# A change to a kernel

A Trainium2 kernel in Tile. Each change is traced through the code before it is run; then its result is given, and at the end why.

## The inputs

From the reference program:

~~~python
D_MODEL = 1024
BATCH = 1
SEQ = 512
DEPTH = 2
GRID_W = 64
Q_BLOCK = 128
ROPE_THETA = 10000.0
EPS = 1e-6
GQA_HEADS = 8
GQA_KV_HEADS = 2
GQA_GROUP = GQA_HEADS // GQA_KV_HEADS
GQA_HEAD_DIM = 64
GQA_WIDTH = GQA_HEADS * GQA_HEAD_DIM
GQA_KV_WIDTH = GQA_KV_HEADS * GQA_HEAD_DIM
MLA_HEADS = 8
MLA_Q_RANK = 256
MLA_KV_RANK = 128
MLA_NOPE_DIM = 64
MLA_ROPE_DIM = 32
MLA_V_DIM = 64
MLA_QK_DIM = MLA_NOPE_DIM + MLA_ROPE_DIM
MLA_WIDTH = MLA_HEADS * MLA_V_DIM
MIX_WIDTH = GQA_WIDTH + MLA_WIDTH
IN_SIZES = (GQA_WIDTH, GQA_KV_WIDTH, GQA_KV_WIDTH, MLA_Q_RANK, MLA_KV_RANK + MLA_ROPE_DIM)
IN_WIDTH = sum(IN_SIZES)
IN_OFFSETS = tuple(int(v) for v in np.cumsum(IN_SIZES)[:-1])
MEM_TOKENS = 256
MEM_HEADS = 4
MEM_HEAD_DIM = 128
MEM_WIDTH = MEM_HEADS * MEM_HEAD_DIM
N_EXPERTS = 16
EXPERT_FF = 512
EC_CAPACITY_FACTOR = 2
kernel_name = "hybrid_gqa_mla_memxattn_ecmoe_encoder"
_drawn_inputs = setup_inputs
def setup_inputs(seed: int = 0) -> dict:
    key = jax.random.key(seed)
    ks = iter(jax.random.split(key, 32))
    L = DEPTH
    def w(shape, fan_in):
        return jax.random.normal(next(ks), shape, jnp.float32) * fan_in ** -0.5
    def gain(shape):
        return 1.0 + 0.02 * jax.random.normal(next(ks), shape, jnp.float32)
    return {
        "x": jax.random.normal(next(ks), (BATCH, SEQ, D_MODEL), jnp.float32),
        "mem": jax.random.normal(next(ks), (BATCH, MEM_TOKENS, D_MODEL), jnp.float32),
        "ln_mix": gain((L, D_MODEL)),
        "w_in": w((L, D_MODEL, IN_WIDTH), D_MODEL),
        "gqa_q_norm": gain((L, GQA_HEAD_DIM)),
        "gqa_k_norm": gain((L, GQA_HEAD_DIM)),
        "mla_q_norm": gain((L, MLA_Q_RANK)),
        "mla_kv_norm": gain((L, MLA_KV_RANK)),
        "w_q_b": w((L, MLA_Q_RANK, MLA_HEADS * MLA_QK_DIM), MLA_Q_RANK),
        "w_kv_b": w((L, MLA_KV_RANK, MLA_HEADS * (MLA_NOPE_DIM + MLA_V_DIM)), MLA_KV_RANK),
        "out_norm_gqa": gain((L, GQA_WIDTH)),
        "out_norm_mla": gain((L, MLA_WIDTH)),
        "w_o": w((L, MIX_WIDTH, D_MODEL), MIX_WIDTH),
        "ln_mem": gain((L, D_MODEL)),
        "ln_mem_kv": gain((L, D_MODEL)),
        "w_mem_q": w((L, D_MODEL, MEM_WIDTH), D_MODEL),
        "w_mem_kv": w((L, D_MODEL, 2 * MEM_WIDTH), D_MODEL),
        "w_mem_o": w((L, MEM_WIDTH, D_MODEL), MEM_WIDTH),
        "ln_ffn": gain((L, D_MODEL)),
        "w_router": w((L, D_MODEL, N_EXPERTS), D_MODEL),
        "w_gate": w((L, N_EXPERTS, D_MODEL, EXPERT_FF), D_MODEL),
        "w_up": w((L, N_EXPERTS, D_MODEL, EXPERT_FF), D_MODEL),
        "w_down": w((L, N_EXPERTS, EXPERT_FF, D_MODEL), EXPERT_FF),
        "ln_final": gain((D_MODEL,)),
    }
def setup_inputs(seed=0):
    import zlib
    import numpy as np
    out = dict(_drawn_inputs(seed))
    spreads = {}
    factors = {'gqa_q_norm': 4.102,
     'gqa_k_norm': 3.811,
     'mla_q_norm': 3.646,
     'out_norm_gqa': 3.047,
     'out_norm_mla': 3.247,
     'ln_mem': 8.0,
     'ln_mem_kv': 8.0,
     'ln_ffn': 3.802,
     'ln_final': 2.922}
    for name, (base, spread) in spreads.items():
        noise = np.random.default_rng([zlib.crc32(name.encode()), seed]).standard_normal(out[name].shape)
        drawn = base * np.exp(spread * noise) if base else spread * noise
        out[name] = __import__('jax').numpy.asarray(drawn.astype(out[name].dtype))
    for name, factor in factors.items():
        out[name] = (out[name] * factor).astype(out[name].dtype)
    return out
~~~

## The kernel

This version passes the check below. Parts that the changes do not touch are left out, as marked.

~~~python
from contextlib import ExitStack
import numpy as np
import concourse.bass as bass
import concourse.tile as tile
from concourse import mybir
from concourse._compat import with_exitstack
F32 = mybir.dt.float32
F32R = mybir.dt.float32r
AF = mybir.ActivationFunctionType
ALU = mybir.AluOpType
AX = mybir.AxisListType
PSUM = bass.MemoryType.PSUM
P = 128
D = 1024
S = 512
L = 2
NB = S // P
ND = D // P
EPS = 1e-6
NE = 16
CAP = 64
FF = 512
EW_KEEP = 2
EW_A = 21
EW_B = 8
NK0 = 1
AFTER = 11
WARM_FROM = (8, 4)
WARM = 3
WARM_T = (1, 3)
XA = (2, 4)
MT = 6
MEM_EARLY = [0, 0, 2, 2]
OUT_EARLY = 3
KEEP_A = 2
KEEP_B = 1
RT = 3
MN = 7
MS = 10
FL_A = 1
P_BUFS = 5
B4 = 11
LA = 4
FO_SPLIT = 4
W_PRIO = 20
PT_M, PT_U, PT_N = 4, (1,), 64
POOL_M, POOL_U, POOL_N = 2, (1,), 64
EVAC_A = [(0, 1), (0, 3), (1, 1), (1, 3)]
EVAC = [(0, 1), (0, 3), (1, 1), (1, 3)]
EARLY = [(2, 2), (3, 0), (3, 2)]
@with_exitstack
def kernel_body(ctx: ExitStack, tc: tile.TileContext, a: dict, out: bass.AP):
    nc = tc.nc
    const = ctx.enter_context(tc.tile_pool(name="const", bufs=1))
    ew = ctx.enter_context(tc.tile_pool(name="ew", bufs=EW_KEEP))
    kt = ctx.enter_context(tc.tile_pool(name="kt", bufs=1))
    ps = ctx.enter_context(tc.tile_pool(name="ps", bufs=8, space=PSUM))
    uid = [0]
    def nm(s):
        uid[0] += 1
        return f"{s}_{uid[0]}"
    def bank():
        return ps.tile([P, 512], F32, tag="ps", name=nm("ps"))
    x = const.tile([P, NB, D], F32, name="x")
    ident = const.tile([P, P], F32, name="ident")
    nc.scalar.dma_start(ident, a["ident"])
    gains = const.tile([P, L, 43], F32, name="gains")
    nc.scalar.dma_start(gains, a["gains"])
    xd = a["x"].rearrange("(b p) d -> p b d", p=P)
    def load_x(i):
        nc.sync.dma_start(x[:, :, i * 256:i * 256 + 256], xd[:, :, i * 256:i * 256 + 256])
    mhalf = const.tile([P, 16], F32, name="mhalf")
    nc.gpsimd.memset(mhalf, -0.5)
    ones = const.tile([P, 1], F32, name="ones")
    nc.gpsimd.memset(ones, 1.0)
    iota = const.tile([P, CAP], F32, name="iota")
    fold = const.tile([P, NE], F32, name="fold")
    ident_r = const.tile([P, P], F32R, name="ident_r")
    def late_constants():
        nc.sync.dma_start(iota, a["iota"])
        nc.sync.dma_start(fold, a["fold"])
        nc.vector.tensor_copy(ident_r, ident)
    G_MIX, G_MEM, G_MKV, G_FFN, G_CQ, G_CKV, G_OG, G_OM = 0, 8, 16, 24, 32, 34, 35, 39
    def gain(l, base, i):
        return gains[:, l, base + i:base + i + 1]
    def rstd(pool, ss, n, width, tag="rs", eps=EPS):
        v = pool.tile([P, n], F32, tag=tag + "v", name=nm("var"), bufs=2)
        nc.vector.tensor_scalar(v, ss, 1.0 / width, eps, op0=ALU.mult, op1=ALU.add)
        r = pool.tile([P, n], F32, tag=tag, name=nm("rstd"), bufs=2)
        nc.gpsimd.tensor_tensor(out=r, in0=v, in1=mhalf[:, :n], op=ALU.pow)
        return r
    def split(dst_hi, dst_lo, src, scale=1.0):
        if isinstance(scale, float) and scale == 1.0:
            i = nc.scalar.copy(dst_hi, src)
            nc.vector.tensor_tensor(out=dst_lo, in0=src, in1=dst_hi.bitcast(F32), op=ALU.subtract)
        else:
            i = nc.scalar.activation(dst_hi, src, AF.Copy, scale=scale)
            nc.vector.scalar_tensor_tensor(out=dst_lo, in0=src, scalar=scale, in1=dst_hi.bitcast(F32),
                                           op0=ALU.mult, op1=ALU.subtract)
        return i
    class Weights:
        def __init__(self, pool, chunks):
            self.pool, self.chunks, self.made, self.dma, self.i = pool, chunks, [], [], 0
        def make(self, ahead):
            while len(self.made) < min(self.i + ahead, len(self.chunks)):
                src, nk, n = self.chunks[len(self.made)]
                raw = self.pool.tile([P, 2, 512], F32, tag="raw", name=nm("raw"), bufs=3)
                hi = self.pool.tile([P, 2, 512], F32R, tag="whi", name=nm("whi"), bufs=2)
                lo = self.pool.tile([P, 2, 512], F32R, tag="wlo", name=nm("wlo"), bufs=2)
                self.dma.append(nc.sync.dma_start(raw[:, :nk, :n], src))
                with tc.high_priority(offset=W_PRIO):
                    split(hi[:, :nk, :n], lo[:, :nk, :n], raw[:, :nk, :n])
                self.made.append((hi, lo))
        def get(self):
            self.make(2)
            self.i += 1
            return self.made[self.i - 1]
    def mm3(o, lh, ll, rh, rl, start, stop):
        nc.tensor.matmul(o, lh, rh, start=start, stop=False)
        nc.tensor.matmul(o, ll, rh, start=False, stop=False)
        nc.tensor.matmul(o, lh, rl, start=False, stop=stop)
    def square_sum(pool, junk, ss, src, n, scale=1.0):
        j = pool.tile([P, 512], mybir.dt.bfloat16, tag="junk", name=nm("junk"), bufs=1) if junk is None else junk
        nc.scalar.activation(j[:, :n], src, AF.Square, scale=scale, accum_out=ss)
    class Norm:
        def __init__(self, src):
            self.src = src
            self.ss = const.tile([P, NB, 2], F32, tag="nss", name=nm("nss"), bufs=3)
            self.v = const.tile([P, NB], F32, tag="nv", name=nm("nv"), bufs=3)
            self.r = const.tile([P, NB], F32, tag="nr", name=nm("nr"), bufs=3)
        def half(self, b, n, pool, junk=None):
            square_sum(pool, junk, self.ss[:, b, n:n + 1], self.src(b)[:, n * 512:(n + 1) * 512], 512)
        def rstd(self, b):
            ss, v = self.ss[:, b, :], self.v[:, b:b + 1]
            nc.vector.tensor_scalar(v, ss[:, 0:1], 1.0 / D, EPS, op0=ALU.mult, op1=ALU.add)
            nc.vector.scalar_tensor_tensor(out=v, in0=ss[:, 1:2], scalar=1.0 / D, in1=v, op0=ALU.mult, op1=ALU.add)
            nc.gpsimd.tensor_tensor(out=self.r[:, b:b + 1], in0=v, in1=mhalf[:, :1], op=ALU.pow)
            return self.r[:, b:b + 1]
        def apply(self, b, dst):
            nc.vector.tensor_scalar(dst, self.src(b), self.rstd(b), None, op0=ALU.mult)
    def x_norm():
        return Norm(lambda b: x[:, b, :])
    def softmax_exp(pool, s, n, groups=1, scale=None):
        m = pool.tile([P, groups], F32, tag="smm", name=nm("smm"), bufs=6)
        nc.vector.tensor_reduce(out=m, in_=s.rearrange("p (g n) -> p g n", g=groups), axis=AX.X, op=ALU.max, negate=True)
        if scale is not None:
            nc.vector.tensor_scalar(m, m, scale, None, op0=ALU.mult)
        p = pool.tile([P, 512], F32, tag="P", name=nm("P"), bufs=P_BUFS)
        z = pool.tile([P, groups], F32, tag="smz", name=nm("smz"), bufs=6)
        for g in range(groups):
            nc.scalar.activation(p[:, g * n:(g + 1) * n], s[:, g * n:(g + 1) * n], AF.Exp,
                                 bias=m[:, g:g + 1], scale=1.0 if scale is None else scale,
                                 accum_out=z[:, g:g + 1])
        return p, z
    def softmax_div(pool, p, z, n, groups=1, pool_engine=False):
        rz = pool.tile([P, groups], F32, tag="smr", name=nm("smr"), bufs=6)
        nc.vector.reciprocal(out=rz, in_=z)
        if pool_engine:
            nc.gpsimd.tensor_tensor(out=p, in0=p, in1=rz.broadcast_to([P, n]), op=ALU.mult)
            return
        for g in range(groups):
            pg = p[:, g * n:(g + 1) * n]
            nc.vector.tensor_scalar(pg, pg, rz[:, g:g + 1], None, op0=ALU.mult)
    ahead = {}
    ks2 = [[2 * i, 2 * i + 1] for i in range(4)]
    for l in range(L):
        core_s, mix_s = ExitStack(), ExitStack()
        cp = core_s.enter_context(tc.tile_pool(name=f"core{l}", bufs=1, reuse_waits="tile"))
        ap = mix_s.enter_context(tc.tile_pool(name=f"mix{l}", bufs=1, reuse_waits="tile"))
        def b4(shape, dt, n):
            return cp.tile(shape, dt, tag="b4", name=nm(n), bufs=B4)
        chunks = []
        for w, n in (("w_in_a", 384), ("w_in_b", 384), ("w_in_c", 416)):
            chunks += [(a[w][l, i], 2, n) for i in range(4)]
        chunks += [(a["w_q_b"][l, g], 2, 384) for g in range(2)]
        for g in range(2):
            chunks += [(a["w_o"][l, g, n, i], 2, 512) for n in range(2) for i in range(2)]
        for w in ("w_mem_k", "w_mem_v", "w_mem_q")[l:]:
            chunks += [(a[w][l, i], 2, 512) for i in range(4)]
        chunks += [(a["w_mem_o"][l, n, i], 2, 512) for n in range(2) for i in range(2)]
        W = Weights(cp, chunks)
        def gemm_tok(his, los, ks, n, post=()):
            acc = [bank() for _ in range(NB)]
            nk = sum(len(k) for k in ks)
            for ci, kk in enumerate(ks):
                wh, wl = W.get()
                for b in range(NB):
                    bs = slice(b * P, (b + 1) * P)
                    for j, k in enumerate(kk):
                        mm3(acc[b][:, :n], his[k][:, bs], los[k][:, bs], wh[:, j, :n], wl[:, j, :n], k == 0, k == nk - 1)
                    if (ci, b) in post:
                        post[ci, b]()
            return acc
        def transposed(xn, nblk, base, kper, also=None, lazy=False):
            his, los = [], []
            def more():
                th = b4([P, kper, nblk * P], F32R, "hTh")
                tl = b4([P, kper, nblk * P], F32R, "hTl")
                for i in range(kper):
                    d = len(his)
                    pt = bank()
                    for b in range(nblk):
                        nc.tensor.transpose(pt[:, b * P:(b + 1) * P], xn(b)[:, d * P:(d + 1) * P], ident)
                    split(th[:, i, :], tl[:, i, :], pt[:, :nblk * P], gain(l, base, d))
                    if also is not None:
                        also(d, pt[:, :nblk * P])
                    his.append(th[:, i, :])
                    los.append(tl[:, i, :])
            if lazy:
                return his, los, more
            while len(his) < ND:
                more()
            return his, los
        def x_transposed(base, lazy=False):
            return transposed(lambda b: x[:, b, :], NB, base, 2, lazy=lazy)
        his, los, more = x_transposed(G_MIX, lazy=True)
        for i in range(2):
            if l == 0:
                load_x(i)
            W.make(i + 1)
        if l == 0:
            load_x(2)
            load_x(3)
        for i in range(XA[l]):
            more()
        mix_norm, ev = x_norm(), ap.tile([P, NB], F32, tag="ev", name=nm("ev"))
        def mix_rstd():
            for b in range(NB):
                for n in range(2):
                    mix_norm.half(b, n, cp)
                mix_norm.rstd(b)
            nc.vector.tensor_scalar(ev, mix_norm.v, EPS, None, op0=ALU.mult)
        tabs = {}
        qkg = ap.tile([P, 128], F32, tag="qkg", name=nm("qkg"))
        rope_m = ap.tile([P, 2, NB, 32], F32, tag="rope_m", name=nm("rope_m"))
        def rope_tables():
            if l == 0:
                late_constants()
            nc.sync.dma_start(qkg, a["qkg"][:, l])
            nc.sync.dma_start(rope_m, a["rope_m"])
            rope_g = ap.tile([P, 2, NB, 64], F32, tag="rope", name=nm("rope_g"))
            nc.sync.dma_start(rope_g, a["rope_g"])
            for nme, goff, sc in (("q", 0, 0.125), ("k", 64, 1.0)):
                g1 = ap.tile([P, 64], F32, tag="g1" + nme, name=nm("g1"))
                nc.gpsimd.tensor_scalar(g1, qkg[:, goff:goff + 64], sc, None, op0=ALU.mult)
                tcos = ap.tile([P, NB, 64], F32, tag="tc" + nme, name=nm("tc"))
                tsin = ap.tile([P, NB, 64], F32, tag="ts" + nme, name=nm("ts"))
                nc.gpsimd.tensor_tensor(out=tcos, in0=rope_g[:, 0], in1=g1.unsqueeze(1).broadcast_to([P, NB, 64]),
                                        op=ALU.mult)
                for hf in range(2):
# ... lines 251 to 255 left out
        qk = ap.tile([P, NB, 768], F32, tag="u12", name=nm("qk"))
        vg = ap.tile([P, NB, 128], F32, tag="vg", name=nm("vg"))
        cq = ap.tile([P, NB, 416], F32, tag="cq", name=nm("cq"))
        def rope_heads(pt, b, dst, nh, tab):
            w = nh * 64
            pt = pt[:, :w]
            j = ap.tile([P, 384], F32, tag="rsq", name=nm("rsq"))
            nc.scalar.square(j[:, :w], pt)
            ss = ap.tile([P, 8], F32, tag="rss", name=nm("rss"), bufs=2)
# ... lines 265 to 269 left out
            t1 = ap.tile([P, 384], F32, tag="rt1", name=nm("rt1"), bufs=RT)
            t1v = t1[:, :w].rearrange("p (h d) -> p h d", d=64)
            nc.vector.tensor_tensor(out=t1v, in0=pv, in1=tcos[:, b:b + 1, :].broadcast_to([P, nh, 64]), op=ALU.mult)
            t2 = ap.tile([P, 384], F32, tag="rt2", name=nm("rt2"), bufs=2)
# ... lines 274 to 280 left out
            def scale():
                for d in dst:
                    nc.vector.tensor_tensor(out=d, in0=t1v, in1=r.unsqueeze(2).broadcast_to([P, nh, 64]), op=ALU.mult)
            late.append(scale)
        late = []
        def flush(keep):
            while len(late) > keep:
                late.pop(0)()
        def q_cols(b, h0, nh):
            return [qk[:, b, h0 * 64:(h0 + nh) * 64].rearrange("p (h d) -> p h d", d=64)]
# ... lines 291 to 293 left out
        def evac_a(b):
            kc = qk[:, b, 512:768].rearrange("p (h r d) -> p h r d", h=2, r=2)
            rope_heads(acc_a[b][:, 0:128], b, [kc[:, :, r, :] for r in range(2)], 2, tabs["k"])
            rope_heads(acc_a[b][:, 256:384], b, q_cols(b, 0, 2), 2, tabs["q"])
            flush(KEEP_A)
            nc.scalar.activation(vg[:, b, :], acc_a[b][:, 128:256], AF.Copy, scale=mix_norm.r[:, b:b + 1])
# ... lines 300 to 304 left out
        def evac_b(b):
            rope_heads(acc_b[b], b, q_cols(b, 2, 6), 6, tabs["q"])
            flush(KEEP_B if b < NB - 1 else 0)
        class Unit:
            pass
        def stage_a(u):
            u.p, u.z = softmax_exp(cp, u.pair.score(u.r, u.qb), S)
        def stage_a2(u):
            softmax_div(cp, u.p, u.z, S, pool_engine=u.i % POOL_M in POOL_U and u.i < POOL_N)
        def stage_b(u):
            if u.w % 4 == 0:
                u.pair.pt = [b4([P, NB, 256], F32, "PT") for _ in range(2)]
            u.pt = u.pair.pt
            pt = bank()
            for tb in range(NB):
                nc.tensor.transpose(pt[:, tb * P:(tb + 1) * P], u.p[:, tb * P:(tb + 1) * P], ident)
            qs = slice(u.qb % 2 * P, u.qb % 2 * P + P)
            copy = nc.vector.tensor_copy if u.i % PT_M in PT_U and u.i < PT_N else nc.scalar.copy
            copy(u.pt[u.r][:, :, qs], pt.rearrange("p (t q) -> p t q", t=NB))
# ... lines 324 to 336 left out
        class Group:
            def __init__(self, gbase, norm=None):
                self.gbase, self.norm, self.h, self.l, self.sq = gbase, norm, [], [], None
            def add(self, o):
                t = b4([P, 2, S], F32R, "oT")
                split(t[:, 0, :], t[:, 1, :], o, gain(l, self.gbase, len(self.h)))
                self.h.append(t[:, 0, :])
                self.l.append(t[:, 1, :])
                s2 = ap.tile([P, S], F32, tag="osq", name=nm("osq"), bufs=2)
                nc.scalar.square(s2, o)
                if self.sq is None:
                    self.sq = s2
                else:
                    nc.gpsimd.tensor_tensor(out=self.sq, in0=self.sq, in1=s2, op=ALU.add)
# ... lines 351 to 369 left out
            def pieces(self):
                return [lambda n=n, b=b: self.block(n, b) for n in range(2) for b in range(NB)]
# ... lines 372 to 378 left out
        def prep_kk():
            kk = ap.tile([P, 2, 2, S], F32R, tag="k8", name=nm("kk"), bufs=2)
            st["kk"] = kk
            for h in range(2):
                pk = bank()
                for b in range(NB):
                    nc.tensor.transpose(pk[:, b * P:(b + 1) * P], qk[:, b, 512 + h * P:512 + h * P + P], ident)
                split(kk[:, h, 0, :], kk[:, h, 1, :], pk)
        def prep_q(hp):
            pq = bank()
            for b in range(NB):
                nc.tensor.transpose(pq[:, b * P:(b + 1) * P], qk[:, b, hp * P:(hp + 1) * P], ident)
            t = ap.tile([P, 2, S], F32R, tag="qm4", name=nm("qs"), bufs=4)
            for r in range(2):
                split(t[r * 64:r * 64 + 64, r, :], t[64 - r * 64:128 - r * 64, r, :], pq[r * 64:r * 64 + 64, :])
            st["q", hp] = t
        def pair_g(hp):
            pr = Pair()
            t, kk, kvh = st["q", hp], st["kk"], hp // 2
            def score(r, qb):
                s = bank()
                for i in range(2):
                    nc.tensor.matmul(s, t[:, r, qb * P:(qb + 1) * P], kk[:, kvh, i, :], start=i == 0, stop=i == 1)
                return s
            pr.score, pr.v, pr.grp = score, (lambda r, tb: vg[:, tb, kvh * 64:kvh * 64 + 64]), grp_g
            return pr
        def kr_rows():
            km = ap.tile([P, 2, 2, S], F32R, tag="k8", name=nm("km"), bufs=2)
            pt = bank()
            for b in range(NB):
                nc.tensor.transpose(pt[:96, b * P:(b + 1) * P], cq[:, b, 320:416], ident)
            for i in range(2):
                split(km[64:96, i, 0, :], km[64:96, i, 1, :], pt[64:96, :])
            st.setdefault("km", []).append(km)
# ... lines 413 to 428 left out
        def mla_q(g, b):
            if g == 0 and b == 0:
                st["qm"] = ap.tile([P, NB, 8, 96], F32, tag="u12", name=nm("qm"))
# ... lines 432 to 443 left out
            t1 = ap.tile([P, 4, 32], F32, tag="mt1", name=nm("mt1"), bufs=2)
            t2 = ap.tile([P, 4, 32], F32, tag="mt2", name=nm("mt2"), bufs=2)
# ... lines 446 to 451 left out
        def mla_kv_load():
            st["kvraw"] = b4([P, 2, 512], F32, "kvraw")
            nc.sync.dma_start(st["kvraw"], a["w_kv_b"][l])
        def mla_kv():
            wkh = b4([P, 2, 512], F32R, "wk")
            wvh = b4([P, 2, 512], F32R, "wv")
            raw = st["kvraw"]
            split(wkh[:, 0, :], wkh[:, 1, :], raw[:, 0, :])
            split(wvh[:, 0, :], wvh[:, 1, :], raw[:, 1, :])
            st["wkh"], st["wvh"] = wkh, wvh
            st["vm"] = ap.tile([P, NB, 512], F32, tag="vm", name=nm("vm"))
        def mla_v(b):
            acc = bank()
            bs = slice(b * P, (b + 1) * P)
            ckvT, wvh, vm = st["ckvT"], st["wvh"], st["vm"]
            mm3(acc, ckvT[:, 0, bs], ckvT[:, 1, bs], wvh[:, 0, :], wvh[:, 1, :], True, True)
            nc.scalar.copy(vm[:, b, :], acc)
        def prep_mk(hp):
            km, wkh, ckvT = st["km"][hp % 2], st["wkh"], st["ckvT"]
            pk = bank()
            hs = slice(hp * P, hp * P + P)
            mm3(pk, wkh[:, 0, hs], wkh[:, 1, hs], ckvT[:, 0, :], ckvT[:, 1, :], True, True)
            for i in range(2):
                split(km[0:64, i, 0, :], km[0:64, i, 1, :], pk[i * 64:i * 64 + 64, :])
        def prep_mq(h):
            qm = st["qm"]
            pq = bank()
            for b in range(NB):
                nc.tensor.transpose(pq[:96, b * P:(b + 1) * P], qm[:, b, h, :], ident)
            t = ap.tile([P, 2, S], F32R, tag="qm4", name=nm("qmT"), bufs=4)
            split(t[:96, 0, :], t[:96, 1, :], pq[:96, :], msc)
            st["qm", h] = t
        def pair_m(hp):
            pr = Pair()
            ts = [st["qm", 2 * hp + r] for r in range(2)]
            km, vm = st["km"][hp % 2], st["vm"]
            def score(r, qb):
                s = bank()
                bs = slice(qb * P, (qb + 1) * P)
                mm3(s, ts[r][:96, 0, bs], ts[r][:96, 1, bs], km[:96, r, 0, :], km[:96, r, 1, :], True, True)
                return s
            pr.score, pr.grp = score, grp_m
            pr.v = lambda r, tb: vm[:, tb, (2 * hp + r) * 64:(2 * hp + r) * 64 + 64]
            return pr
        hooks = {}
        def at(i, f):
            hooks.setdefault(i, []).append(f)
# ... lines 499 to 517 left out
        def mem_prelude():
            mn = [b4([P, D], F32, "mn") for _ in range(2)]
            norm = Norm(lambda b: mn[b])
            for b in range(2):
                nc.sync.dma_start(mn[b], a["mem"][:, b, :])
            for b in range(2):
                for n in range(2):
                    norm.half(b, n, cp)
                norm.apply(b, mn[b])
            mem_in["n"] = mn
        class Stream:
            def __init__(self, makers, hooks):
                self.makers, self.hooks, self.units, self.t = makers, hooks, [], 0
                self.n = 8 * len(makers)
# ... lines 532 to 550 left out
            def finish(self):
                last = max(self.n + LA, max(self.hooks))
                while self.t <= last:
                    self.step()
        stream = Stream([lambda hp=hp: pair_g(hp) for hp in range(4)] + [lambda hp=hp: pair_m(hp) for hp in range(4)],
                        hooks)
        post = {cb: lambda b=b: evac_b(b) for b, cb in enumerate(EVAC)}
        for cb in EARLY:
            post[cb] = stream.step
        acc = gemm_tok(his, los, ks2, 416, post=post)
        css = ap.tile([P, 2, NB], F32, tag="css", name=nm("css"))
# ... lines 562 to 564 left out
        def mla_sums(b):
            for i, sl in enumerate((slice(0, 256), slice(256, 384))):
                j = ap.tile([P, 256], F32, tag="cjunk", name=nm("cjunk"))
                c = cq[:, b, sl]
                nc.vector.scalar_tensor_tensor(out=j[:, :c.shape[-1]], in0=c, scalar=1.0, in1=c, op0=ALU.mult,
                                               op1=ALU.mult, accum_out=css[:, i, b:b + 1])
        def mla_norm():
            st["rq"] = rstd(ap, css[:, 0, :], NB, 256, tag="rcq")
            st["rkv"] = rstd(ap, css[:, 1, :], NB, 128, tag="rckv")
            kt1 = ap.tile([P, NB, 32], F32, tag="kt1", name=nm("kt1"))
            kt2 = ap.tile([P, NB, 32], F32, tag="kt2", name=nm("kt2"))
            kr = cq[:, :, 384:416]
            nc.gpsimd.tensor_tensor(out=kt1, in0=kr, in1=rope_m[:, 0], op=ALU.mult)
            nc.gpsimd.tensor_tensor(out=kt2[:, :, 0:16], in0=kr[:, :, 16:32], in1=rope_m[:, 1, :, 0:16], op=ALU.mult)
            nc.gpsimd.tensor_tensor(out=kt2[:, :, 16:32], in0=kr[:, :, 0:16], in1=rope_m[:, 1, :, 16:32], op=ALU.mult)
            nc.gpsimd.tensor_tensor(out=kr, in0=kt1, in1=kt2, op=ALU.add)
        def mla_scale(b):
            nc.vector.tensor_scalar(cq[:, b, 256:384], cq[:, b, 256:384], st["rkv"][:, b:b + 1], None, op0=ALU.mult)
        for b in range(NB):
            hooks.setdefault(len(EARLY) + 1 + b, []).append(lambda b=b: mla_sums(b))
            at(MS + b, lambda b=b: mla_scale(b))
        hooks[MN].append(mla_norm)
        at(62, mem_prelude)
# ... lines 588 to 593 left out
        ewa = moe.enter_context(tc.tile_pool(name=f"ewa{l}", bufs=EW_A, side="right", reuse_waits="tile"))
        def ring_tile():
            return ewa.tile([P, 1024], F32, tag="ew", name=nm("ew"), bufs=EW_A)
# ... lines 597 to 600 left out
            def next_gain(d, pt):
                nc.scalar.activation(mt[d // 4][:, d % 4, :], pt, AF.Copy, scale=gain(l + 1, G_MKV, d))
# ... lines 603 to 637 left out
        def out_part(n, b, ks):
            if n not in wo:
                wo[n] = [W.get() for _ in range(2)]
            if (n, b) not in early:
                early[n, b] = bank()
            acc = early[n, b]
            bs = slice(b * P, (b + 1) * P)
            for k in ks:
                wh, wl = wo[n][k // 2]
                mm3(acc, oh[k][:, bs], ol[k][:, bs], wh[:, k % 2, :], wl[:, k % 2, :], k == 0, k == 3)
            return acc
# ... lines 649 to 711 left out
        def next_keys(ks):
            if ks[0] == 0:
                t = kt.tile([P, 1024], F32, tag="kt", name=nm("kT"))
# ... lines 715 to 725 left out
        wr = cp.tile([P, ND, NE], F32, tag="wr", name=nm("wr"))
        nc.sync.dma_start(wr, a["wr"][:, l])
        wrg = cp.tile([P, ND, 32], F32, tag="wrg", name=nm("wrg"))
# ... lines 729 to 732 left out
        lgt = cp.tile([P, NB, P], F32, tag="P", name=nm("lgt"), bufs=P_BUFS)
        aff = const.tile([P, NB, NE], F32, tag="aff", name=nm("aff"))
        def out_block(n, b):
            acc = out_part(n, b, (2, 3) if (n, b) in early else range(4))
            xs = x[:, b, n * 512:(n + 1) * 512]
            nc.vector.tensor_tensor(out=xs, in0=acc, in1=xs, op=ALU.add)
            ffn_norm.half(b, n, cp)
            if n == 1:
                ffn_norm.rstd(b)
        ht = {}
        def features(n, b):
            if n == 0:
                ht[b] = b4([P, ND, P], F32, "rht")
            pt = bank()
            for i in range(4):
                d = n * 4 + i
                nc.tensor.transpose(pt[:, i * P:(i + 1) * P], x[:, b, d * P:(d + 1) * P], ident)
            src = pt.rearrange("p (d t) -> p d t", d=4)
            nc.scalar.copy(ht[b][:, n * 4:n * 4 + 2, :], src[:, 0:2])
            nc.vector.tensor_copy(ht[b][:, n * 4 + 2:n * 4 + 4, :], src[:, 2:4])
        def logits(n, b):
            if n == 0:
                plg[b] = bank()
            for j in range(4):
                d = n * 4 + j
                nc.tensor.matmul(plg[b][32 * j:32 * j + 32, 0:P], wrg[:, d, :], ht[b][:, d, :], start=n == 0, stop=n == 1)
            if n == 1:
                nc.scalar.copy(lgt[:, b, :], plg[b][:, 0:P])
        def scaled(b):
            nc.tensor.matmul(plg[b][:, P:P + NE], lgt[:, b, :], fold, start=True, stop=True)
        def affinity(b):
            lg, r = plg[b][:, P:P + NE], ffn_norm.r[:, b:b + 1]
            m = cp.tile([P, 1], F32, tag="am", name=nm("am"), bufs=2)
            nc.vector.tensor_reduce(out=m, in_=lg, axis=AX.X, op=ALU.max, negate=True)
            nc.vector.tensor_scalar(m, m, r, None, op0=ALU.mult)
            z = cp.tile([P, 1], F32, tag="az", name=nm("az"), bufs=2)
            nc.scalar.activation(aff[:, b, :], lg, AF.Exp, bias=m, scale=r, accum_out=z)
            rz = cp.tile([P, 1], F32, tag="ar", name=nm("ar"), bufs=2)
            nc.vector.reciprocal(out=rz, in_=z)
            nc.vector.tensor_scalar(aff[:, b, :], aff[:, b, :], rz, None, op0=ALU.mult)
        def turned(b):
            if b == 0:
                plg["T"] = bank()
            nc.tensor.transpose(plg["T"][:NE, b * P:(b + 1) * P], aff[:, b, :], ident)
# ... lines 777 to 794 left out
        mp = moe.enter_context(tc.tile_pool(name=f"moe{l}", bufs=1, reuse_waits="tile"))
        xh = mp.tile([P, NB, D], F32R, tag="xh", name=nm("xh"))
        xl = mp.tile([P, NB, D], F32R, name=nm("xl"))
        small = mp.tile([P, 1024], F32, tag="xg", name=nm("small"), bufs=3)
# ... lines 799 to 801 left out
        affs = mp.tile([P, NB, NE, 2, 2], F32R, name=nm("affs"))
        pos = mp.tile([P, 4, NB, 4], F32, name=nm("pos"))
        ewb = moe.enter_context(tc.tile_pool(name=f"ewb{l}", bufs=EW_B, reuse_waits="tile"))
# ... lines 805 to 814 left out
        work = mp.tile([P, 2, S], F32, tag="oh", name=nm("work"), bufs=1)
        wk, cs = work[:NE, 0, :], work[:NE, 1, :]
        idle = bank()
        def warm(behind, n):
            nc.tensor.matmul(idle[:8, 0:P], behind, ident[:NE, :], start=True, stop=True)
            for _ in range(n):
                nc.tensor.matmul(idle, xh[:, 0, 0:P], xh[:, 0, 0:512], start=True, stop=True)
# ... lines 822 to 841 left out
            def pair(q, cs):
                use.extend((2 * q + i, c) for c in cs for i in range(2))
# ... lines 844 to 861 left out
        def load(u, slot):
            src = a["moe"][l, use[u][0], use[u][1]]
            if len(slot) == 2:
                parts = [pool.tile([P, 512], F32, tag=tag, name=nm("ew"), bufs=bufs) for pool, tag, bufs in slot]
                for i in range(2):
                    nc.sync.dma_start(parts[i], src[:, i * 512:i * 512 + 512])
            else:
                pool, tag, bufs = slot
                t = pool.tile([P, 1024], F32, tag=tag, name=nm("ew"), bufs=bufs)
                nc.sync.dma_start(t, src)
                parts = [t[:, i * 512:i * 512 + 512] for i in range(2)]
            loaded[u] = parts
# ... lines 874 to 878 left out
        def chunk(e, c):
            u = used[0]
            used[0] += 1
            assert use[u] == (e, c)
            if u not in loaded:
                load(u, ring[(u - len(ring) - len(once)) % len(ring)])
            return loaded.pop(u)
        class Experts:
            pass
        def gather(g):
            oh = mp.tile([P, NB, 256], F32R, tag="oh", name=nm("oh"), bufs=1)
# ... lines 890 to 895 left out
            for i, e in enumerate(prs):
                e.p = 2 * g + i
                e.xg = mp.tile([P, ND, P], F32, tag="xg", name=nm("xg"), bufs=3)
            def fill(d):
                pg = bank()
                for b in range(NB):
                    nc.tensor.matmul(pg[:, :256], xh[:, b, d * P:(d + 1) * P], oh[:, b, :], start=b == 0, stop=False)
                    nc.tensor.matmul(pg[:, :256], xl[:, b, d * P:(d + 1) * P], oh[:, b, :], start=False,
                                     stop=b == NB - 1)
                for i, e in enumerate(prs):
                    nc.scalar.activation(e.xg[:, d, :], pg[:, i * P:i * P + P], AF.Copy, scale=gain(l, G_FFN, d))
# ... lines 907 to 910 left out
        def selection(e):
            pS = bank()
            pSr = pS.bitcast(F32R)
            for b in range(NB):
                nc.tensor.transpose(pSr[:, b * P:(b + 1) * P], e.oh[:, b, :], ident_r)
            e.sel = mp.tile([P, S], F32R, tag="sel", name=nm("sel"), bufs=1)
            nc.scalar.copy(e.sel, pS)
        def gates(e):
            pgt = bank()
            for b in range(NB):
                nc.tensor.matmul(pgt[:, 0:8], e.oh[:, b, :],
                                 affs[:, b, 2 * e.p:2 * e.p + 2].rearrange("p e h c -> p (e h c)"),
                                 start=b == 0, stop=b == NB - 1)
            e.gt = mp.tile([P, 2], F32, tag="gt", name=nm("gt"), bufs=2)
            g2 = mp.tile([P, 2], F32, tag="g2", name=nm("g2"), bufs=2)
            for i in range(2):
                sl = slice(i * 64, i * 64 + 64)
                nc.vector.tensor_copy(g2[sl, :], pgt[sl, 4 * i:4 * i + 2])
                nc.vector.tensor_tensor(out=e.gt[sl, :], in0=pgt[sl, 4 * i + 2:4 * i + 4], in1=g2[sl, :], op=ALU.add)
        def up_half(e, acc, w, kc):
            for j in range(4):
                k = kc * 4 + j
                if j % 2 == 0:
                    ch = [chunk(2 * e.p + i, w * 4 + k // 2) for i in range(2)]
                while e.fill and len(e.fill) > ND - 3 - k:
                    e.fill.pop(0)()
                for i in range(2):
                    nc.tensor.matmul(acc[i * 64:i * 64 + 64, :], e.xg[:, k, i * 64:i * 64 + 64],
                                     ch[i][j % 2], start=k == 0, stop=k == 7)
        def hid_t(e):
            pH = bank()
            for f in range(4):
                nc.tensor.transpose(pH[:, f * P:(f + 1) * P], e.hid[:, f * P:(f + 1) * P], ident)
            e.y = []
            e.hT = mp.tile([P, 4, P], F32, tag="sg", name=nm("hT"), bufs=1)
            nc.scalar.copy(e.hT, pH.rearrange("p (f s) -> p f s", f=4))
        def down(e, n, parts=(0, 1)):
# ... lines 948 to 956 left out
            if parts[-1] == 1:
                t = mp.tile([P, 2, 512], F32R, tag="y", name=nm("y"), bufs=2)
                e.last = split(t[:, 0, :], t[:, 1, :], e.py)
                e.y.append((t[:, 0, :], t[:, 1, :]))
        def scatter(e, n):
            last = l == L - 1 and e.p == NE // 2 - 1
            for b in range(NB):
# ... lines 964 to 969 left out
                if last and n == 0:
                    if b == 0:
                        e.out = mp.tile([P, NB, D], F32, tag="xh", name=nm("fo"))
# ... lines 973 to 977 left out
        def half(b, n):
            last_norm.half(b, n, mp, mp.tile([P, 1024], F32, tag="xg", name=nm("junk"), bufs=3))
        def final(b, o):
            r = last_norm.r[:, b:b + 1]
            nc.scalar.activation(o[:, 0:512], o[:, 0:512], AF.Copy, scale=r)
            nc.vector.scalar_tensor_tensor(out=o[:, 512:1024], in0=x[:, b, 512:1024], scalar=r, in1=lnf[:, 512:1024],
                                           op0=ALU.mult, op1=ALU.mult)
            if FO_SPLIT > b:
                nc.sync.dma_start(out[b * P:(b + 1) * P, :], o)
            else:
                for n in range(2):
                    nc.sync.dma_start(out[b * P:(b + 1) * P, n * 512:n * 512 + 512], o[:, n * 512:n * 512 + 512])
        last_norm = x_norm()
        prev = None
        for g in range(4):
            for e in gather(g):
# ... lines 994 to 1013 left out
                sg = mp.tile([P, FF], F32, tag="sg", name=nm("sg"), bufs=1)
# ... lines 1015 to 1021 left out
        if l == L - 1:
            lnf = mp.tile([P, D], F32, tag="oh", name=nm("lnf"), bufs=1)
# ... lines 1024 to 1034 left out
def _rope_tables(rot):
    axis = rot // 2
    row = np.repeat(np.arange(S // 64, dtype=np.float32), 64)
    col = np.tile(np.arange(64, dtype=np.float32), S // 64)
    inv = np.float32(10000.0) ** (-np.arange(0, axis, 2, dtype=np.float32) / np.float32(axis))
    ang = np.concatenate([row[:, None] * inv[None, :], col[:, None] * inv[None, :]], axis=-1).astype(np.float32)
    c, s = np.cos(ang), np.sin(ang)
    t = np.stack([np.concatenate([c, c], -1), np.concatenate([-s, s], -1)])
    return np.ascontiguousarray(t.reshape(2, NB, P, rot).transpose(2, 0, 1, 3)).astype(np.float32)
def _layout(i):
    def kchunk(w, nk):
        l, k, n = w.shape
        return np.ascontiguousarray(w.reshape(l, k // (P * nk), nk, P, n).transpose(0, 1, 3, 2, 4))
    def cols(g):
        return g.reshape(L, -1, P)
# ... lines 1050 to 1063 left out
    a["fold"] = np.tile(np.eye(32, NE, dtype=np.float32), (4, 1))
# ... lines 1065 to 1086 left out
def kernel(**inputs):
    import concourse.bacc as bacc
    from concourse.bass_utils import run_bass_kernel_spmd
    arrays = _layout({k: np.asarray(v) for k, v in inputs.items()})
    nc = bacc.Bacc("TRN2", target_bir_lowering=False, num_devices=1)
    aps = {k: nc.dram_tensor(k, v.shape, mybir.dt.from_np(v.dtype), kind="ExternalInput").ap()
           for k, v in arrays.items()}
    out = nc.dram_tensor("out", (S, D), F32, kind="ExternalOutput").ap()
    with tile.TileContext(nc) as tc:
        kernel_body(tc, aps, out)
    r = run_bass_kernel_spmd(nc, [arrays], core_ids=[0])
    return r.results[0]["out"].reshape(1, S, D)
~~~

## The check

Each version is built for the chip and then run in the instruction-level simulator with its race detector on. The run must end, and the outputs must be finite and agree with the reference within bounds. A version can fail by a data race, a semaphore race, a deadlock, NaN or inf, wrong values, a read of memory that it has not written, or a refusal by the build. The simulator fills memory that was never written with NaN and refuses most reads of bytes that still belong to an earlier tile. Tile gives a tile its slot at its first write; tiles of one tag take their slots in the order in which the code first writes them, while other ready work may be reordered; a deadlock over slots is found when the kernel is built.

## Change 1, to the kernel above

~~~diff
--- before.py
+++ after.py
@@ -47,7 +47,7 @@
 POOL_M, POOL_U, POOL_N = 2, (1,), 64
 EVAC_A = [(0, 1), (0, 3), (1, 1), (1, 3)]
 EVAC = [(0, 1), (0, 3), (1, 1), (1, 3)]
-EARLY = [(2, 2), (3, 0), (3, 2)]
+EARLY = [(2, 2), (2, 3), (3, 0), (3, 2)]
 @with_exitstack
 def kernel_body(ctx: ExitStack, tc: tile.TileContext, a: dict, out: bass.AP):
     nc = tc.nc
~~~

### Trace

1. There is one hunk. `EARLY` goes from `[(2, 2), (3, 0), (3, 2)]` to `[(2, 2), (2, 3), (3, 0), (3, 2)]`. It is used in two places: `for cb in EARLY: post[cb] = stream.step`, and the hook index `len(EARLY) + 1 + b`. Touched: the keys of `post`, when stream steps run relative to the third `gemm_tok`, and the hook slots of `mla_sums`. These involve PSUM tag "ps" (8 banks) and tiles `css` and `cq`. No shape changes.

2. `post` keys. `post = {cb: ... for b, cb in enumerate(EVAC)}` holds (0,1), (0,3), (1,1), (1,3). Does (2,3) overwrite an evacuation? No, it is a new key. `ks2` has four chunks (ci 0..3) and b runs 0..3, so (2,3) is reached once per layer, right after (2,2). All four `evac_b` calls have already been issued, and the one at (1,3) does `flush(0)`. This closes.

3. Banks. During this GEMM `acc` holds four banks, and `acc_b` was last read in `evac_b(3)` and its flush. The four steps inside the GEMM use the remaining banks for scores and preparation. `score` takes one bank, and its readers in `softmax_exp` (the `tensor_reduce` and `activation`) depend on nothing in the GEMM. The body of `step` and the hooks at the lowest indices are left out, so the exact bank count of step t=3 cannot be formed. With LA = 4, nothing printed shows a cycle.

4. Stream counter. `self.t` starts at 0, and the three early steps used to run t = 0, 1, 2 before the `mla_sums` hooks were registered. Now four run: t = 0, 1, 2, 3. The new indices are 4 + 1 + b = 5, 6, 7, 8, and the old ones were 4, 5, 6, 7. Is any hook registered behind the counter? The lowest is 5 and the next step is t = 4, so none is missed. Also, `hooks[MN].append(mla_norm)` needs key 7: `mla_sums(2)` creates it if nothing else has. This closes.

5. Order of the sums against their consumer. `MN = 7`, and `mla_norm` is appended to `hooks[7]`. In the old code `mla_sums(3)` was at 3 + 1 + 3 = 7 and was appended before `mla_norm`, so all four columns existed. In the new code `hooks[7]` ends with `mla_sums(2)`, then `mla_norm`. `mla_sums(3)` is at 8, one step later.

6. What does `mla_norm` read? `st["rq"] = rstd(ap, css[:, 0, :], NB, 256, tag="rcq")` and `css[:, 1, :]`, both with n = 4. In `rstd`, `nc.vector.tensor_scalar(v, ss, 1.0 / width, eps, ...)` takes all four columns in one instruction. The writers of `css` in print are the `accum_out=css[:, i, b:b + 1]` lines of `mla_sums(b)`. Trips: hook 5 writes column 0, hook 6 column 1, hook 7 column 2, and then the read takes columns 0..3. Column 3 is written only at hook 8.

7. Could something else fill column 3? `css = ap.tile([P, 2, NB], ...)` is only an allocation. Lines 562 to 564 follow it and are left out; they sit where the evacuation of `acc` into `cq` would be expected, and no printed line shows a memset of `css`. Could scheduling move `mla_sums(3)` ahead? No: dependencies follow traced order, so a write traced after the read is a write-after-read and must wait for it.

8. Effect in layer 0. `css` has its own tag in pool `mix0`, with one buffer and no earlier user in print, so column 3 is never-written memory, which the simulator holds as NaN. The first reader is the VectorE `tensor_scalar` in `rstd`. Downstream, `rkv[:, 3:4]` would scale `cq[:, 3, 256:384]` in `mla_scale(3)` at hook 13, and NaN would spread to the keys and values of token block 3. The fault needs no special schedule.

9. Remaining places. `mla_scale` stays at `MS + b` = 10..13, after hook 8, so `cq` columns 256:384 are still squared before scaling. `mla_norm` also rotates `kr = cq[:, :, 384:416]`, which the sums do not read (their slices end at 384). Both close.

10. Weighing. The certain fault is the read of `css[:, :, 3]` at hook 7, one hook before its only printed writer at hook 8, in layer 0 already. The bank question of step 3 is only possible. The expected failure is a read of never-written memory; the same read might instead be reported as NaN, which is the nearest alternative.

Verdict before the run: it reads memory that it has not written, or goes out of bounds (chance of passing: 4 in 100).

### Result

The version read memory that it had not written, or went out of bounds.

~~~text
RuntimeError: Attempt to read data for sbuf tensor css_191_847 (id: 177) accessed memory that's partially uninitialized
~~~

## Trying a fix

Steps 5 to 8 found it: the message's `css_191_847` (id 177), "partially uninitialized", is `css`, whose column 3 `mla_norm` reads at hook 7 before hook 8 writes it. The repair must put every sum at or before `MN`; capping their slots leaves `mla_norm` and its consumers in place.

~~~diff
--- before.py
+++ after.py
@@ -582,5 +582,5 @@
             nc.vector.tensor_scalar(cq[:, b, 256:384], cq[:, b, 256:384], st["rkv"][:, b:b + 1], None, op0=ALU.mult)
         for b in range(NB):
-            hooks.setdefault(len(EARLY) + 1 + b, []).append(lambda b=b: mla_sums(b))
+            hooks.setdefault(min(len(EARLY) + 1 + b, MN), []).append(lambda b=b: mla_sums(b))
             at(MS + b, lambda b=b: mla_scale(b))
         hooks[MN].append(mla_norm)
~~~

The sums now take hooks 5, 6, 7 and 7, and `mla_norm` is appended to hook 7 after both, so all four columns are written first. The fourth early step stays. Two sums in one step only reuse `cjunk`, whose slot Tile guards. The remaining risk is a fault of the earlier stream step t=3 that the message hid, in hooks that are left out; the build accepted its slots, so this weighs little. Chance of passing: 91 in 100.

The patched version passed the check.

The pass confirms that all four sums now precede `mla_norm`, so the patch cures the fault and keeps all four `EARLY` steps; the patched version was not run on a chip. It gives up the separate step for `mla_sums(3)`, which now shares hook 7 with `mla_sums(2)`. Raising `MN` to 8 is another place to mend, untested, and hooks that are left out may read the results at 8. The forecast's "the build accepted its slots" holds, since the message came from the simulator.

## Why change 1 failed

The rule that unwritten bytes may as a rule not be read is the simulator's; the hook indices come from the code. The slots of the sums follow the length of `EARLY`, while `MN` fixes their reader. Before the change three entries put `mla_sums(3)` in hook 7, appended ahead of `mla_norm`.

A chip would be harmed (not run): by the code, column 3 of `rq` and `rkv` would come from whatever bytes lay there, and `mla_scale(3)` would multiply by it.

The trace in hindsight. The forecast was right. Steps 5 and 6 decided it, and both hold. Recounted, the indices 5 to 8 and the scale hooks 10 to 13 hold. One clause of step 3 does not, though nothing in the verdict rests on it: the flush does not read `acc_b`, because the printed `scale` that it runs reads `t1v` and `r`, and `t1` is a tile of the SBUF pool `ap`. Step 3 left the bank count open because `step` is left out; the patched version keeps the fourth early step and passed, so the banks suffice for it. Step 7 relied in part on lines 562 to 564, which are left out; the message rules out their filling `css` completely. Steps 4 to 6 take hook index as step order, which `step` would show; the message and the pass of the patched version agree.

To carry over. When a list's length sets when producers are hooked, recompute the last producer's index and compare it with any fixed index at which a consumer reads all their results.
